# YOCO decoder step: FFNs, pooling, window attention and normalised outputs

A Trainium2 kernel in Tile, and a series of changes to it. Each change is traced through the code, then its result is given.

The kernel keeps eight transposed activation tiles `x[k]` of 520 token columns in SBUF and runs four FFNs over them, with pooling, a K and V projection and windowed attention between them. `Weights` brings weights in by DMA, and most fp32 operands are split into a high and a low F32R part so that three TensorE matmuls per term accumulate in PSUM. An FFN starts with plain tiles, whose `hooks` interleave the norm and the Strassen sums with the matmuls, and goes on with `strassen_tile`. `rstd_tok` and `rstd_all` turn the squares gathered in `acc` into the per-token factor `R`, which scales the gate results and the down projection. Dependencies follow the order in which the code traces accesses, and slots of a tag are reused once earlier readers have finished.

## The inputs

The reference program's inputs, by name, type and shape:

~~~text
x_prompt: float32 [1, 512, 1024]
x_sample: float32 [8, 1, 1024]
state_pool: float32 [1, 8, 15, 1024]
cache_k_win: float32 [8, 128, 4, 64]
cache_v_win: float32 [8, 128, 4, 64]
norm_g: float32 [2, 3, 1024]
ffn_w_gate: float32 [2, 2, 1024, 2816]
ffn_w_up: float32 [2, 2, 1024, 2816]
ffn_w_down: float32 [2, 2, 2816, 1024]
pool_w: float32 [1, 4, 256, 256]
pool_scale: float32 [1, 1024]
kv_norm_g: float32 [1024]
w_kv: float32 [1024, 512]
w_q: float32 [1, 1024, 1024]
w_o: float32 [1, 1024, 1024]
attn_sinks: float32 [1, 16]
final_norm_g: float32 [1024]
~~~

## The kernel

This version passes the check below. Parts that the changes do not touch are left out, as marked.

~~~python
import math
from contextlib import ExitStack
import numpy as np
import concourse.bass as bass
import concourse.tile as tile
from concourse import mybir
from concourse.masks import make_identity
from concourse._compat import with_exitstack
F32 = mybir.dt.float32
F32R = mybir.dt.float32r
I32 = mybir.dt.int32
AF = mybir.ActivationFunctionType
ALU = mybir.AluOpType
AX = mybir.AxisListType
P = 128
D = 1024
KT = 8
FF = 2816
SP = 512
NS = 8
TOK = SP + NS
TW = TOK + NS
H = TOK // 2
PARTS = (8, 8, 6)
LAG = 2
NPL = (2, 2, 2, 2)
HD = 64
NB = SP // P
WINS = (2, 4, 8, 16)
EPS = 1e-5
PAST = 2048
NEG = -1.0e30
C_MASK = 0
C_COS = C_MASK + 512
C_SIN = C_COS + TOK
C_SEL = C_SIN + TOK
C_AB = C_SEL + 32
C_END = C_AB + 2
B_G = 0
B_S = 512
B_T = 520
B_W = 776
def shape_constants():
    c = np.zeros((P, C_END), np.float32)
    q = np.arange(P)[:, None]
    j = np.arange(256)[None, :]
    ok = (j > q) & (j <= q + P)
    c[:, C_MASK : C_MASK + 256] = np.where(j <= q, 0.0, NEG)
    c[:, C_MASK + 256 : C_MASK + 512] = np.where(ok, 0.0, NEG)
    pos = np.concatenate([np.arange(SP), np.full(NS, PAST)]).astype(np.float32)
    inv = np.power(500000.0, -np.arange(8) * (2.0 / 16)).astype(np.float32)
    ang = (inv[:, None] * pos[None, :]).astype(np.float32).astype(np.float64)
# ... lines 53 to 78 left out
def rows(raw):
    return raw.rearrange("p k c -> p (k c)").rearrange("p (r k c) -> p r k c", r=2, k=KT)
class Weights:
    def __init__(self, nc, rawp, splp, chunks_ahead, ahead):
        self.nc, self.rawp, self.splp = nc, rawp, splp
        self.ca, self.ahead = chunks_ahead, ahead
        self.chunks, self.items = [], []
        self.nl = self.na = self.ns = self.ng = 0
        self.late = None
    def chunk(self, *dmas):
        self.chunks.append([list(dmas), None, None])
        return len(self.chunks) - 1
    def piece(self, ch, view):
        self.items.append([ch, view, None])
    def last(self):
        if self.late is not None:
            self.piece(*self.late)
            self.late = None
    def load(self, i):
        while self.nl <= min(i, len(self.chunks) - 1):
            self.begin(len(self.chunks[self.nl][0]))
            self.nl += 1
    def begin(self, n):
        c = self.chunks[self.nl]
        if c[1] is None:
            c[1] = self.rawp.tile([P, KT, 256], F32, tag="raw", name=f"raw{self.nl}")
        for f in c[0][:n]:
            f(c[1])
        c[0] = c[0][n:]
    def add_up(self, i):
        while self.na <= min(i, len(self.chunks) - 1):
            c = self.chunks[self.na]
            if c[2]:
                c[2](c[1])
            self.na += 1
    def sums(self, ch, again):
        G, V, tmp = self.nc.gpsimd, self.nc.vector, {}
        def blk(raw, r, c):
            return rows(raw)[:, r - 1, 4 * c - 4 : 4 * c, :]
        def loaded(raw):
            s1 = self.splp.tile([P, 4, P], F32, tag="S", name="S", bufs=4)
            tmp[1] = s1
            again(s1)
            G.dma_start(s1, blk(raw, 2, 2), accum_op=ALU.add)
            G.dma_start(blk(raw, 2, 1), blk(raw, 1, 1), accum_op=ALU.add)
        self.chunks[ch][2] = loaded
        def s2(raw):
            V.tensor_tensor(blk(raw, 1, 1), blk(raw, 1, 1), tmp[1], op=ALU.add)
            return blk(raw, 1, 1)
        def s4(raw):
            V.tensor_tensor(blk(raw, 1, 2), blk(raw, 1, 2), blk(raw, 1, 1), op=ALU.add)
            return blk(raw, 1, 2)
        self.piece(ch, lambda raw: blk(raw, 1, 1))
        self.piece(ch, lambda raw: tmp[1])
        self.last()
        self.piece(ch, s2)
        self.piece(ch, lambda raw: blk(raw, 1, 2))
        self.piece(ch, s4)
        self.piece(ch, lambda raw: blk(raw, 2, 1))
        self.late = (ch, lambda raw: blk(raw, 2, 2))
    def _split(self, i):
        nc = self.nc
        while self.ns <= min(i, len(self.items) - 1):
# ... lines 142 to 146 left out
            wh = self.splp.tile([P, 4, P], F32R, tag="wh", name="wh")
            wl = self.splp.tile([P, 4, P], F32R, tag="wl", name="wl")
# ... lines 149 to 159 left out
    def get(self):
        self._split(self.ng)
        w = self.items[self.ng][2]
        self.ng += 1
        return w
    def prefetch(self):
        self._split(self.ng - 1 + self.ahead)
@with_exitstack
def yoco_step(ctx, tc, ins, outs):
# ... lines 169 to 172 left out
    V, S, T = nc.vector, nc.scalar, nc.tensor
    cp = ctx.enter_context(tc.tile_pool(name="cp", bufs=1))
    big = ctx.enter_context(tc.tile_pool(name="big", bufs=8))
    rawp = ctx.enter_context(tc.tile_pool(name="rawp", bufs=3))
    splp = ctx.enter_context(tc.tile_pool(name="splp", bufs=6))
    psp = ctx.enter_context(tc.tile_pool(name="psp", bufs=4, space=bass.MemoryType.PSUM))
    cnt = [0]
    def duo():
        cnt[0] += 1
        return psp.tile([P, 2, 512], F32, tag="ps", name=f"ps{cnt[0]}")
    def ps():
        return duo()[:, 0, :]
    def pair(tags, shape, dtype=F32R):
        return tuple(big.tile(shape, dtype, tag=t, name=t) for t in tags)
    XX, TT, HH = ("xh", "xl"), ("th", "tl"), ("hh", "hl")
    def split(dst, src, scale=None):
        hi, lo = dst
        if scale is None:
            S.activation(hi, src, AF.Copy)
            V.tensor_tensor(lo, src, hi.bitcast(F32), op=ALU.subtract)
        else:
            S.activation(hi, src, AF.Copy, scale=scale)
            V.scalar_tensor_tensor(lo, src, scale, hi.bitcast(F32), op0=ALU.mult, op1=ALU.subtract)
    def later(ins):
        return tc.keep_in_program_order(ins)
    W = Weights(nc, rawp, splp, 2, 5)
    def ld(dst, src):
        return lambda raw: later(nc.sync.dma_start(dst(raw), src))
    def plain(ch, kt, col):
        n = (kt + 1) // 2
        for k0, k1 in ((0, n), (n, kt)):
            W.piece(ch, lambda raw, k0=k0, k1=k1: raw[:, k0:k1, col : col + P])
            W.last()
# ... lines 206 to 273 left out
                W.piece(ch, lambda raw, m=m: half(raw)[:, :, m * P : (m + 1) * P])
    plan_ffn(1, 1)
    ident = cp.tile([P, P], F32, name="ident")
    make_identity(nc, ident)
    ones = cp.tile([P, P], F32, name="ones")
    V.memset(ones, 1.0)
    acc = cp.tile([P, TW], F32, name="acc")
    V.memset(acc[:, TOK:], 0.0)
    x = [cp.tile([P, TOK], F32, name=f"x{k}") for k in range(KT)]
    gT = cp.tile([P, 72], F32, name="gT")
    def gcol(n, k):
        return gT[:, n * 8 + k : n * 8 + k + 1]
    N_KV, N_FIN, N_PS = 6, 7, 8
    r_tok = cp.tile([P, 8], F32, name="r_tok")
    R = cp.tile([P, TOK], F32, name="R")
    def hcols(t, hf):
        return t[:, hf * H : (hf + 1) * H]
    def halves(t):
        return t.rearrange("p (h c) -> p h c", h=2)
    def square(k, pool, tag, order=lambda ins: ins):
        sq = pool.tile([P, TOK], F32, tag=tag, name="sq", bufs=1 if tag == "rp0" else 2)
        S.activation(sq, x[k], AF.Square)
        if k == 0:
            order(V.tensor_copy(acc[:, :TOK], sq))
        else:
            order(V.tensor_tensor(acc[:, :TOK], acc[:, :TOK], sq, op=ALU.add))
    pss_ = [None]
    nsb = [4]
    def rstd_tok():
        pss_[0] = duo()
        pss = pss_[0][:, 0, :]
        for t in range(5):
            lo = t * P if t < 4 else 400
            T.matmul(pss[:, t : t + 1], acc[:, lo : lo + P], ones[:, 0:1], start=True, stop=True)
        v = cp.tile([P, 5], F32, tag="nv", name="nv")
        y = cp.tile([P, 5], F32, tag="ny", name="ny")
        t1 = cp.tile([P, 5], F32, tag="nt", name="nt")
        V.tensor_scalar(v, pss[:, :5], 1.0 / D, EPS, op0=ALU.mult, op1=ALU.add)
        V.tensor_scalar(y.bitcast(I32), v.bitcast(I32), 1, None, op0=ALU.arith_shift_right)
        V.tensor_scalar(y.bitcast(I32), y.bitcast(I32), -1.0, float(0x5F3759DF), op0=ALU.mult, op1=ALU.add)
        for it in range(3):
            V.tensor_tensor(t1, y, y, op=ALU.mult)
            V.scalar_tensor_tensor(t1, t1, -0.5, v, op0=ALU.mult, op1=ALU.mult)
            o = r_tok[:, :5] if it == 2 else y
            V.scalar_tensor_tensor(o, t1, 1.5, y, op0=ALU.add, op1=ALU.mult)
    def rstd_all(pool):
        dg2 = pool.tile([P, NS], F32, tag="dg2", name="dg2", bufs=1)
        pr, pr2 = pss_[0][:, 1, :], pss_[0][:, 0, 8 : 8 + NS]
        for t in range(4):
            dg = pool.tile([P, P], F32, tag="dg", name="dg", bufs=4)
            V.tensor_scalar(dg, ident, r_tok[:, t : t + 1], None, op0=ALU.mult)
            T.matmul(pr[:, t * P : (t + 1) * P], ones, dg, start=True, stop=True)
        V.tensor_scalar(dg2, ident[:, 112:120], r_tok[:, 4:5], None, op0=ALU.mult)
        T.matmul(pr2, ones, dg2, start=True, stop=True)
        S.copy(R[:, :SP], pr)
        S.copy(R[:, SP:], pr2)
    def terms(w, xx):
        return ((w[0], xx[0]), (w[0], xx[1]), (w[1], xx[0]))
    def mm(w, kk, mov, banks, first, last, halves=(0, 1)):
        for i, (a, b) in enumerate(terms(w, mov)):
            for hf in halves:
                T.matmul(
                    banks[:, hf, :H],
                    a[:, kk, :],
                    hcols(b, hf),
                    start=(first and i == 0),
                    stop=(last and i == 2),
                )
    def mm_tile(mov, banks, prefetch=True):
        nk = len(mov)
        n = (nk + 1) // 2
        for k0, k1 in ((0, n), (n, nk)):
            w = W.get()
            if prefetch:
                W.prefetch()
            for k in range(k0, k1):
                mm(w, k - k0, mov[k], banks, k == 0, k == nk - 1)
    def product(mov, bank, more=False):
        w = W.get()
        W.prefetch()
        for kk in range(4):
            for i, (a, b) in enumerate(terms(w, mov[kk])):
                T.matmul(
                    bank[:, :H],
                    a[:, kk, :],
                    b,
                    start=(not more and kk == 0 and i == 0),
                    stop=(kk == 3 and i == 2),
                    skip_group_check=more,
                )
    def hidden(g, hs):
        hp = pair(hs.tags, [P, TOK])
        split(hp, g)
        hs.append(hp)
    class Hidden(list):
        def __init__(self, tags):
            self.tags = tags
    def plain_tile(tmp, mov, hs, hooks):
        pg, pu = duo(), duo()
        for k0 in (0, 4):
            for banks in (pg, pu):
                w = W.get()
                W.prefetch()
                for k in range(k0, k0 + 4):
                    mm(w, k - k0, mov[k], banks, k == 0, k == KT - 1)
                if hooks:
                    hooks.pop(0)()
        g = tmp.tile([P, TOK], F32, tag="g", name="g")
        t = tmp.tile([P, TOK], F32, tag="t", name="t")
        V.tensor_tensor(halves(g), pg[:, :, :H], halves(R), op=ALU.mult)
        S.activation(t, g, AF.Silu)
        V.scalar_tensor_tensor(halves(g), pu[:, :, :H], -1.0, halves(t), op0=ALU.mult, op1=ALU.mult)
        hidden(g, hs)
    unfinished = []
    def finish():
        if unfinished:
            unfinished.pop()()
    def strassen_tile(tmp, xx, tt, hs):
        B = lambda src, ks, hf: [tuple(hcols(z, hf) for z in src[k]) for k in ks]
        lo, up = range(4), range(4, 8)
        g = tmp.tile([P, TOK], F32, tag="g", name="g")
        t = tmp.tile([P, TOK], F32, tag="t", name="t")
        sa = tmp.tile([P, TOK], F32, tag="sa", name="sa")
        sb = tmp.tile([P, H], F32, tag="sb", name="sb", bufs=nsb[0])
        a, c = duo()[:, 0, :], duo()
        product(B(xx, lo, 0), a)
        S.copy(hcols(sa, 0), a[:, :H])
        product(B(tt, lo, 0), c[:, 1, :])
        S.copy(sb, c[:, 1, :H])
        finish()
        product(B(tt, lo, 1), a, True)
        S.copy(hcols(sa, 1), a[:, :H])
        product(B(xx, up, 0), c[:, 0, :])
        product(B(xx, up, 1), c[:, 1, :], True)
        V.tensor_tensor(halves(g), halves(sa), c[:, :, :H], op=ALU.add)
        V.tensor_tensor(g, g, R, op=ALU.mult)
        S.activation(t, g, AF.Silu)
        product(B(tt, up, 0), a, True)
        V.tensor_tensor(sb, sb, a[:, :H], op=ALU.add)
        def rest():
            V.tensor_tensor(hcols(g, 1), sb, hcols(t, 1), op=ALU.mult)
            product(B(tt, up, 1), a, True)
            V.tensor_tensor(hcols(g, 0), a[:, :H], hcols(t, 0), op=ALU.mult)
            hidden(g, hs)
        unfinished.append(rest)
    def sums(tmp, n, tt):
        for k in range(4):
            xa = tmp.tile([P, TOK], F32, tag="sa", name="xa")
            xb = tmp.tile([P, TOK], F32, tag="sa", name="xb")
            for kk, xn in ((k, xa), (k + 4, xb)):
                S.activation(xn, x[kk], AF.Copy, scale=gcol(n, kk))
            t12 = tmp.tile([P, TOK], F32, tag="sb", name="t12", bufs=nsb[0])
            t34 = tmp.tile([P, TOK], F32, tag="sb", name="t34", bufs=nsb[0])
            b11, b12, b21, b22 = hcols(xa, 0), hcols(xa, 1), hcols(xb, 0), hcols(xb, 1)
            t1, t2, t3, t4 = hcols(t12, 0), hcols(t12, 1), hcols(t34, 0), hcols(t34, 1)
            V.tensor_tensor(t1, b11, b12, op=ALU.subtract)
            V.scalar_tensor_tensor(t2, t1, -1.0, b22, op0=ALU.mult, op1=ALU.subtract)
            tt[k] = pair(TT, [P, TOK])
            split(tt[k], t12)
            yield
            V.tensor_tensor(t3, b22, b12, op=ALU.subtract)
            V.scalar_tensor_tensor(t4, t2, -1.0, b21, op0=ALU.mult, op1=ALU.subtract)
            tt[k + 4] = pair(TT, [P, TOK])
            split(tt[k + 4], t34)
            yield
    def ffn(fi, tmp, mov, hooks, tt, tags, after, before_last=None):
        j = 0
        for pi, n in enumerate(PARTS):
            last = pi == len(PARTS) - 1
            hs = Hidden(tags)
            for _ in range(n):
                if j < NPL[fi]:
                    plain_tile(tmp, mov, hs, hooks)
                else:
                    while hooks:
                        hooks.pop(0)()
                    strassen_tile(tmp, mov, tt, hs)
                j += 1
            nk = (n + 1) // 2
            for m0 in range(0, KT, 2):
                banks = {m: duo() for m in (m0, m0 + 1)}
                if m0 == 0:
                    late = []
                    for m in (0, 1):
                        for k0, k1 in ((0, nk), (nk, n)):
                            w = W.get()
                            for k in range(k0, min(k1, n - 1)):
                                mm(w, k - k0, hs[k], banks[m], k == 0, False)
                            finish()
                        late.append((w, m))
                    for w, m in late:
                        mm(w, n - 1 - nk, hs[n - 1], banks[m], False, True)
                    W.prefetch()
                for m in (m0, m0 + 1):
                    if m0:
                        mm_tile(hs, banks[m])
                    u = tmp.tile([P, TOK], F32, tag="sb", name="u", bufs=nsb[0])
                    V.tensor_tensor(halves(u), banks[m][:, :, :H], halves(R), op=ALU.mult)
                    V.scalar_tensor_tensor(x[m], u, -0.5, x[m], op0=ALU.mult, op1=ALU.add)
                    if last:
                        if before_last is not None:
                            next(before_last, None)
                        after(m)
    def ff_pool():
        return tc.tile_pool(name="ff", bufs=2)
    def deferred(n, tmp, tag, tags, lst, w=TOK):
        def f(k):
            z = pair(tags, [P, w])
            split(tuple(a[:, :TOK] for a in z), x[k], gcol(n, k))
            lst.append(z)
            square(k, tmp, tag)
        return f
    def start_hooks(tmp, n, tt):
        steps = sums(tmp, n, tt)
        step = lambda: next(steps, None)
        return [step, rstd_tok, lambda: rstd_all(tmp)] + [step] * 8
    mov1 = []
    with ff_pool() as tmp:
        grow = tmp.tile([72, P], F32, tag="g", name="grow")
        nc.scalar.dma_start(grow[0:48, :], norm_g.rearrange("l n (k p) -> (l n k) p", p=P))
        xs = [big.tile([NS, 512], F32, tag=t, name="xs") for t in HH]
        for i in range(2):
# ... lines 496 to 499 left out
        sinks = cp.tile([P, 64], F32, name="sinks")
        nsinks = cp.tile([P, 64], F32, name="nsinks")
        sink_s = cp.tile([P, 2], F32, name="sink_s")
        sraw = cp.tile([P, 16], F32, name="sraw")
        xv = x_prompt[0].rearrange("(b p) c -> p b c", p=P)
        xt = {}
        for c in range(4):
            for b2 in range(2):
                xt[c, b2] = big.tile([P, 2, 256], F32, tag=TT[b2], name="xt")
                eng = nc.scalar if b2 and c < 2 else nc.sync
                later(eng.dma_start(xt[c, b2], xv[:, 2 * b2 : 2 * b2 + 2, c * 256 : (c + 1) * 256]))
            if c in (0, 2):
                W.begin(2)
        W.load(2)
        mov0, tt = [], {}
        for k in range(KT):
            if k == 0:
# ... lines 517 to 538 left out
        sel = cp.tile([P, 34], F32, name="sel")
        sts = cp.tile([P, KT, NS], F32, name="sts")
        def pool_prep():
            wp3 = pool_w[0].rearrange("g (k p) c -> p (g k) c", p=P)
            def raw(shape, src):
                r = splp.tile(shape, F32, tag="S", name="pr", bufs=4)
                nc.scalar.dma_start(r, src)
                return r
            st = [raw([120, 512], state_pool[0, :, :, i * 512 : (i + 1) * 512].rearrange("b r c -> (b r) c")) for i in (0, 1)]
            nc.scalar.dma_start(sel, consts[:, C_SEL : C_SEL + 34])
            pst = ps()
            for k in range(KT):
                T.matmul(
                    pst[:, k * NS : (k + 1) * NS],
                    st[k // 4][:, (k % 4) * P : (k % 4 + 1) * P],
                    sel[:120, (k // 2) * NS : (k // 2 + 1) * NS],
                    start=True,
                    stop=True,
                )
            V.tensor_copy(sts, pst[:, : KT * NS].rearrange("p (k s) -> p k s", k=KT))
            yield
            raws = []
            for i in range(4):
                raws.append(raw([P, 2, 256], wp3[:, 2 * i : 2 * i + 2, :]))
            for i in range(4):
                prep["w", i] = pair(TT, [P, 2, 256])
                split(prep["w", i], raws[i])
                raws.append(raw([P, 512], bands[:, i, :512]))
                yield
            for i in range(4):
                G = big.tile([P, B_T], F32R, tag="th", name="G")
                S.activation(G[:, :512], raws[4 + i], AF.Copy)
                prep["G", i] = G
                raws.append(raw([P, B_W - 512], bands[:, i, 512:]))
            yield
            for i in range(4):
                S.activation(prep["G", i][:, 512:], raws[8 + i][:, : B_T - 512], AF.Copy)
                bt = big.tile([P, 2, 256], F32R, tag="tl", name="bt")
                split((bt[:, 0, :], bt[:, 1, :]), raws[8 + i][:, B_T - 512 :])
                prep["T", i] = bt
                if i % 2:
                    yield
        ffn(0, tmp, mov0, start_hooks(tmp, 0, tt), tt, HH, deferred(1, tmp, "g", XX, mov1, TW), pool_prep())
    with tc.tile_pool(name="pm", bufs=2) as pm:
        for k in range(KT):
            split(tuple(z[:, TOK:TW] for z in mov1[k]), sts[:, k, :])
        tok0 = (0, 128, 256, 384, 400)
        r5 = pm.tile([P, 1], F32, name="r5", bufs=1)
        def zt(gi):
            pd = duo()
            banks = [pd[:, 0, :], pd[:, 1, :], ps()]
            wh, wl = prep["w", gi]
            views = []
            for tau in range(5):
                o = banks[tau // 2][:, (tau % 2) * 256 : (tau % 2) * 256 + 256]
                views.append(o)
                n = 0
                for kk in range(2):
                    xh, xl = mov1[2 * gi + kk]
                    s = slice(tok0[tau], tok0[tau] + P)
                    for a, b in ((xh, wh), (xh, wl), (xl, wh)):
                        T.matmul(o, a[:, s], b[:, kk, :], start=(n == 0), stop=(n == 5))
                        n += 1
            return views
        def zt_evac(views):
            zh = pm.tile([P, 5, 256], F32R, tag="zh", name="zh")
            zl = pm.tile([P, 5, 256], F32R, tag="zl", name="zl")
            for tau in range(5):
                split((zh[:, tau, :], zl[:, tau, :]), views[tau], r_tok[:, tau : tau + 1] if tau < 4 else r5)
            return zh, zl
        def band(gi, zz):
            zh, zl = zz
            Gt, (th, tl) = prep["G", gi], (prep["T", gi][:, 0, :], prep["T", gi][:, 1, :])
            G = lambda c: Gt[:, B_G + c : B_G + c + 256]
# ... lines 613 to 641 left out
        hx = pm.tile([P, KT, P], F32, name="hx", bufs=1)
# ... lines 643 to 658 left out
        for m in range(KT):
            square(m, pm, "sq", later)
        for a in range(2):
            pt = ps()
            for k in range(4):
                T.transpose(pt[:120, k * P : (k + 1) * P], hx[:, a * 4 + k, 0:120], ident)
            hrow = splp.tile([120, 512], F32, tag="S", name="hrow", bufs=4)
            S.activation(hrow, pt[:120, :], AF.Copy, scale=r_tok[:120, 4:5])
            cols = slice(a * 512, (a + 1) * 512)
            nc.gpsimd.dma_start(pool_prompt[0, 0, :, cols], hrow[97:112, :])
            nc.gpsimd.dma_start(pool_sample[0, :, 14, cols], hrow[112:120, :])
    movk = []
    with ff_pool() as tmp:
        later(nc.sync.dma_start(pool_sample[0, :, 0:14, :], state_pool[0, :, 1:15, :]))
        for dst, src in ((k_win_s, cache_k), (v_win_s, cache_v)):
            later(
                nc.sync.dma_start(
                    dst[:, 0:127].rearrange("b s g d -> b s (g d)"), src[:, 1:128].rearrange("b s g d -> b s (g d)")
                )
            )
        later(nc.sync.dma_start(sraw, attn_sinks.broadcast_to([P, 16])))
        for b in range(NS):
            later(nc.sync.dma_start(sink_s[b * 16 : (b + 1) * 16, 0:1], attn_sinks.rearrange("l h -> h l")))
        tt = {}
        ffn(1, tmp, mov2, start_hooks(tmp, 2, tt), tt, HH, deferred(N_KV, tmp, "g", XX, movk))
    kvs = ExitStack()
    kvp = kvs.enter_context(tc.tile_pool(name="kvp", bufs=1))
    kT = [kvp.tile([P, TOK], F32, tag="kT", name=f"kT{g}", bufs=2) for g in range(2)]
    vtok = kvp.tile([P, NB, 256], F32, name="vtok")
    knew = kvp.tile([NS, 256], F32, name="knew")
    vnew = kvp.tile([NS, 256], F32, name="vnew")
    swap = [i + 8 if i < 8 else i - 8 if i < 16 else i for i in range(32)]
    def rope(out, banks, cosr, sinr, pool, tags):
        n = 1 if tags[0] == "rp0" else 2
        raw = pool.tile([P, TOK], F32, tag=tags[0], name="rp0", bufs=n)
        sw = pool.tile([P, TOK], F32, tag=tags[1], name="rp1", bufs=n)
        S.copy(halves(raw), banks[:, :, :H])
        V.tensor_tensor(halves(out), banks[:, :, :H], halves(cosr), op=ALU.mult)
        V.stream_shuffle(sw, raw, swap)
        V.tensor_tensor(sw, sw, sinr, op=ALU.mult)
        V.tensor_tensor(out, out, sw, op=ALU.add)
    mov4 = []
    nsb[0] = 3
    with ff_pool() as tmp:
        s4 = sinks.rearrange("p (g i b e) -> p g i b e", g=2, i=4, b=4)
        sr = sraw.rearrange("p (g e i) -> p g i e", g=2, e=2)
        for b in range(4):
            for g in range(2):
                V.tensor_copy(s4[:, g, :, b, :], sr[:, g])
        V.tensor_scalar(nsinks, sinks, -1.0, None, op0=ALU.mult)
        V.tensor_scalar(sink_s[:, 1:2], sink_s[:, 0:1], -1.0, None, op0=ALU.mult)
        cs = rawp.tile([P, 2, TOK], F32, tag="raw", name="cs")
        nc.scalar.dma_start(cs.rearrange("p a t -> p (a t)"), consts[:, C_COS : C_COS + 2 * TOK])
        def kv_pass(after):
            banks = [duo() for _ in range(2)]
            for k0 in (0, 4):
                ws = [W.get(), W.get()]
                W.prefetch()
                for k in range(k0, k0 + 4):
                    for w, bk in zip(ws, banks):
                        mm(w, k - k0, movk[k], bk, k == 0, k == KT - 1)
                    after(k)
            return banks
        def during_k(k):
            if k == 1:
                rstd_tok()
            if k == 3:
                rstd_all(tmp)
        mov3, tt = [], {}
        steps = sums(tmp, 3, tt)
        def during_v(k):
            mov3.append(pair(HH, [P, TOK]))
            split(mov3[k], x[k], gcol(3, k))
            if k >= 4:
                next(steps)
# ... lines 734 to 739 left out
        vT = [tmp.tile([P, TOK], F32, tag="g", name="vT") for g in range(2)]
        for g in range(2):
            V.tensor_tensor(halves(vT[g]), vb[g][:, :, :H], halves(R), op=ALU.mult)
        def outputs():
            win = tmp.tile([P, 256], F32, tag="t", name="win")
            pk = ps()
            for g in range(2):
                T.transpose(pk[:, g * P : (g + 1) * P], kT[g][:, 384:512], ident)
                T.transpose(pk[:NS, 256 + g * P : 256 + (g + 1) * P], kT[g][:, SP:], ident)
            S.copy(win, pk[:, :256])
            S.copy(knew, pk[:NS, 256:512])
            nc.gpsimd.dma_start(k_win_p[0].rearrange("s g d -> s (g d)"), win)
            nc.gpsimd.dma_start(k_win_s[:, 127].rearrange("b g d -> b (g d)"), knew)
            for b2 in range(2):
                pv = ps()
                for b in (2 * b2, 2 * b2 + 1):
                    for g in range(2):
                        o = (b % 2) * 256 + g * P
                        T.transpose(pv[:, o : o + P], vT[g][:, b * P : (b + 1) * P], ident)
                S.copy(vtok[:, 2 * b2 : 2 * b2 + 2, :], pv.rearrange("p (b c) -> p b c", b=2))
            nc.gpsimd.dma_start(v_win_p[0].rearrange("s g d -> s (g d)"), vtok[:, 3, :])
            pvs = ps()
            for g in range(2):
                T.transpose(pvs[:NS, g * P : (g + 1) * P], vT[g][:, SP:], ident)
            S.copy(vnew, pvs[:NS, :256])
            nc.gpsimd.dma_start(v_win_s[:, 127].rearrange("b g d -> b (g d)"), vnew)
        step = lambda: next(steps, None)
        hooks = [step, outputs] + [step] * 4
        ffn(2, tmp, mov3, hooks, tt, XX, deferred(4, tmp, "g", HH, mov4))
    nsb[0] = 4
    mov5, mov6 = [], []
    with tc.tile_pool(name="at", bufs=2) as at:
        cst = at.tile([P, 512], F32, name="cst", bufs=1)
        nc.scalar.dma_start(cst, consts[:, C_MASK : C_MASK + 512])
        cosq, sinq = pair(XX, [P, TOK], F32)
        nc.scalar.dma_start(cosq, consts[:, C_COS : C_COS + TOK])
        nc.scalar.dma_start(sinq, consts[:, C_SIN : C_SIN + TOK])
        kc = rawp.tile([P, NS, 256], F32, tag="raw", name="kc")
        vc = [splp.tile([P, 2, 256], F32, tag="S", name="vc", bufs=4) for _ in range(4)]
# ... lines 779 to 783 left out
        qz = at.tile([P, 2, 2, 4, NS], F32, name="qz", bufs=1)
        nc.gpsimd.memset(qz, 0.0)
        oS = at.tile([P, KT, NS], F32, name="oS", bufs=1)
        oT = [big.tile([P, SP], F32, tag="th", name="oT") for t in range(KT)]
        kk, vv = [], []
        for g in range(2):
            kk.append(pair(("tl", "tl"), [P, SP]))
            split(kk[g], kT[g][:, :SP])
        for b2 in range(2):
            vv.append(pair(("tl", "tl"), [P, 2, 256]))
            split(vv[b2], vtok[:, 2 * b2 : 2 * b2 + 2, :])
        def q_half(banks, k0):
            w = W.get()
            W.prefetch()
            for k in range(k0, k0 + 4):
                mm(w, k - k0, mov4[k], banks, k == 0, k == KT - 1)
        def q_evac(t, banks):
            qT = at.tile([P, TOK], F32, tag="qT", name="qT", bufs=1)
            rope(qT, banks, cosq, sinq, at, ("rp0", "rp1"))
            qq = pair(XX, [P, SP])
            split(qq, qT[:, :SP])
            for e in range(2):
                rows = slice(e * 64, e * 64 + 64)
                V.tensor_copy(qz[rows, t // 4, e, t % 4, :], qT[rows, SP:])
            return qq
        class Unit:
            def __init__(self, t, h):
                self.t, self.h = t, h
                self.bs = (2 * h, 2 * h + 1)
# ... lines 813 to 827 left out
            def softmax(self):
                c0 = self.t * 8 + self.h * 4
                mx, nm, es, den = (at.tile([P, 4], F32, tag=n, name=n) for n in ("mx", "nm", "es", "den"))
                self.sms = []
                for bi, b in enumerate(self.bs):
                    if (2 * self.t + self.h) % 3 < 2:
                        sm = at.tile([P, 512], F32, tag="sm", name="sm", bufs=4)
                    else:
                        sm = kvp.tile([P, TOK], F32, tag="kT", name="sm", bufs=2)
# ... lines 837 to 862 left out
            def turn(self):
                self.pts = []
                both = duo()
                for bi, b in enumerate(self.bs):
                    kts = (0,) if b == 0 else (0, 1)
                    pt = both[:, bi, :]
                    for kt in kts:
                        for e in range(2):
                            T.transpose(
                                pt[:, kt * 256 + e * P : kt * 256 + (e + 1) * P],
                                self.sms[bi][:, e * 256 + kt * P : e * 256 + (kt + 1) * P],
                                ident,
                            )
                    n = len(kts) * 256
                    pp = pair(XX, [P, 512])
                    split(tuple(z[:, :n] for z in pp), pt[:, :n])
                    self.pts.append(pp)
            def values(self):
                gp = self.t // 4
                po = ps()
                for bi, b in enumerate(self.bs):
# ... lines 884 to 886 left out
                    for kt in kts:
# ... lines 888 to 891 left out
                        for a, p_ in ((vh, pth), (vl, pth), (vh, ptl)):
                            T.matmul(
# ... lines 894 to 896 left out
                                start=(n == 0),
                                stop=(n == 3 * len(kts) - 1),
                            )
                            n += 1
                po3 = po.rearrange("p (b e q) -> p b e q", b=2, e=2)
                for e in range(2):
                    rows = slice(e * 64, e * 64 + 64)
                    dst = oT[self.t][rows, self.bs[0] * P : (self.bs[1] + 1) * P].rearrange("p (b q) -> p b q", b=2)
                    S.copy(dst, po3[rows, :, e, :])
        qb, qq = {}, {}
        def q_part(t, h):
            if h == 0:
                qb[t] = duo()
            q_half(qb[t], 4 * h)
        for h in (0, 1):
            q_part(0, h)
        rstd_tok()
        q_part(1, 0)
        rstd_all(at)
        q_part(1, 1)
        for tab in (cosq, sinq):
            V.scalar_tensor_tensor(tab, tab, 0.125, R, op0=ALU.mult, op1=ALU.mult)
        for h in (0, 1):
            q_part(2, h)
        qq[0] = q_evac(0, qb[0])
# ... lines 922 to 926 left out
        prT = at.tile([P, P], F32, name="prT", bufs=1)
        def turn_keys(b):
            pk = ps()
            for g in range(2):
                T.transpose(pk[:, g * P : (g + 1) * P], kc[:, b, g * P : (g + 1) * P], ident)
            S.copy(kc[:, b, :], pk[:, :256])
        def sample_scores(pd, bs):
            for b in bs:
                for g in range(2):
                    c0 = b * 16 + g * 8
                    T.matmul(
                        pd[:, 0, c0 : c0 + 8],
                        kc[:, b, g * P : (g + 1) * P],
                        qz[:, g, :, :, b],
                        start=True,
                        stop=True,
                    )
        def sample_softmax(pd):
            sT = at.tile([P, P], F32, name="sT", bufs=1)
            V.tensor_copy(sT, pd[:, 0, :P])
            T.transpose(pd[:, 1, :P], sT, ident)
            smx = at.tile([P, 4], F32, name="smx", bufs=1)
            pr = at.tile([P, P], F32, name="pr", bufs=1)
# ... lines 950 to 956 left out
            return pr
        def sample_values(pd, pr, bs):
            if bs[0] == 0:
                T.transpose(pd[:, 0, :P], pr, ident)
# ... lines 961 to 979 left out
        def o_split():
            t = len(mov5)
            z = pair(HH, [P, TOK])
            split(tuple(a[:, :SP] for a in z), oT[t])
            mov5.append(z)
        def o_samples(t):
            split(tuple(a[:, SP:TOK] for a in mov5[t]), oS[:, t, :])
        parts = {}
        def o_part(m, k0, halves_=(0, 1), after=None):
            if m not in parts:
                parts[m] = duo(), W.get()
                W.prefetch()
            bank, w = parts[m]
            for k in range(k0, k0 + 4):
                mm(w, k - k0, mov5[k], bank, k == k0, k == k0 + 3, halves_)
            if halves_[-1] == 1:
                V.tensor_tensor(halves(x[m]), bank[:, :, :H], halves(x[m]), op=ALU.add)
                del parts[m]
                if after is not None:
                    after(m)
# ... lines 1000 to 1040 left out
    with ff_pool() as tmp:
        tt, yt = {}, {}
        def turn(k, xg):
            pd = duo()
            pa, pb = pd[:, 0, :], pd[:, 1, :]
            for t in range(4):
                T.transpose(pa[:, t * P : (t + 1) * P], xg[:, t * P : (t + 1) * P], ident)
            T.transpose(pb[:120, :P], xg[:, 400:520], ident)
            for t in range(5):
                n = P if t < 4 else 120
                if k % 4 == 0:
                    yt[t, k // 4] = big.tile([P, 512], F32, tag=XX[k // 4], name="yt")
                dst = yt[t, k // 4][:n, (k % 4) * P : (k % 4 + 1) * P]
                src = pa[:, t * P : (t + 1) * P] if t < 4 else pb[:120, :P]
                if t % 2:
                    S.copy(dst, src)
                else:
                    V.tensor_copy(dst, src)
        waiting = []
        def final_after(k):
            square(k, tmp, "g")
            xg = tmp.tile([P, TOK], F32, tag="t", name="xg")
            S.activation(xg, x[k], AF.Copy, scale=gcol(N_FIN, k))
            if waiting:
                turn(*waiting.pop())
            waiting.append((k, xg))
        ffn(3, tmp, mov6, start_hooks(tmp, 5, tt), tt, HH, final_after)
        turn(*waiting.pop())
        rstd_tok()
        for t in range(5):
            n = P if t < 4 else 120
            for a in range(2):
                y = yt[t, a][:n, :]
                if a:
                    S.activation(y, y, AF.Copy, scale=r_tok[:n, t : t + 1])
                else:
                    V.tensor_scalar(y, y, r_tok[:n, t : t + 1], None, op0=ALU.mult)
                cols = slice(a * 512, (a + 1) * 512)
                eng = nc.sync if a else nc.scalar
                if t < 4:
                    eng.dma_start(y_prompt[0, t * P : (t + 1) * P, cols], y)
                else:
                    eng.dma_start(y_sample[:, 0, cols], yt[t, a][112:120, :])
_INS = ['x_prompt', 'x_sample', 'state_pool', 'cache_k_win', 'cache_v_win', 'norm_g', 'ffn_w_gate', 'ffn_w_up',
        'ffn_w_down', 'pool_w', 'pool_scale', 'kv_norm_g', 'w_kv', 'w_q', 'w_o', 'attn_sinks', 'final_norm_g']
_OUTS = [((1, 512, 1024), 'float32'), ((8, 1, 1024), 'float32'), ((1, 1, 15, 1024), 'float32'),
         ((1, 8, 15, 1024), 'float32'), ((1, 128, 4, 64), 'float32'), ((1, 128, 4, 64), 'float32'),
         ((8, 128, 4, 64), 'float32'), ((8, 128, 4, 64), 'float32')]
def kernel(**inputs):
# ... lines 1090 to 1097 left out
    for name, a in given.items():
        arrays[f"in_{name}_dram"] = a
        args.append(nc.dram_tensor(f"in_{name}_dram", a.shape, mybir.dt.from_np(a.dtype), kind="ExternalInput").ap())
    outs = []
    for i, (shape, dtype) in enumerate(_OUTS):
        dt = mybir.dt.from_np(np.dtype(dtype))
        outs.append(nc.dram_tensor(f"out_{i}_dram", shape, dt, kind="ExternalOutput").ap())
# ... lines 1105 to 1109 left out
~~~

## The check

Each version is built for the chip and then run in the instruction-level simulator with its race detector on. The run must end, and the outputs must be finite and agree with the reference within bounds. A version can fail by a data race (a PSUM bank conflict among them), a semaphore race, a deadlock, NaN or inf, wrong values, a read of memory that it has not written, or a refusal by the build. The simulator fills memory that was never written with NaN and refuses most reads of bytes that still belong to an earlier tile. Tile gives a tile its slot at its first write; tiles of one tag take their slots in the order in which the code first writes them, while other ready work may be reordered; a deadlock over slots is found when the kernel is built.

## Change 1, to the kernel above

~~~diff
--- before.py
+++ after.py
@@ -23,7 +23,7 @@
 H = TOK // 2
 PARTS = (8, 8, 6)
 LAG = 2
-NPL = (2, 2, 2, 2)
+NPL = (3, 2, 2, 2)
 HD = 64
 NB = SP // P
 WINS = (2, 4, 8, 16)
@@ -308,7 +308,7 @@
         v = cp.tile([P, 5], F32, tag="nv", name="nv")
         y = cp.tile([P, 5], F32, tag="ny", name="ny")
         t1 = cp.tile([P, 5], F32, tag="nt", name="nt")
-        V.tensor_scalar(v, pss[:, :5], 1.0 / D, EPS, op0=ALU.mult, op1=ALU.add)
+        later(V.tensor_scalar(v, pss[:, :5], 1.0 / D, EPS, op0=ALU.mult, op1=ALU.add))
         V.tensor_scalar(y.bitcast(I32), v.bitcast(I32), 1, None, op0=ALU.arith_shift_right)
         V.tensor_scalar(y.bitcast(I32), y.bitcast(I32), -1.0, float(0x5F3759DF), op0=ALU.mult, op1=ALU.add)
         for it in range(3):
@@ -316,15 +316,13 @@
             V.scalar_tensor_tensor(t1, t1, -0.5, v, op0=ALU.mult, op1=ALU.mult)
             o = r_tok[:, :5] if it == 2 else y
             V.scalar_tensor_tensor(o, t1, 1.5, y, op0=ALU.add, op1=ALU.mult)
-    def rstd_all(pool):
-        dg2 = pool.tile([P, NS], F32, tag="dg2", name="dg2", bufs=1)
+    def rstd_all():
         pr, pr2 = pss_[0][:, 1, :], pss_[0][:, 0, 8 : 8 + NS]
         for t in range(4):
-            dg = pool.tile([P, P], F32, tag="dg", name="dg", bufs=4)
-            V.tensor_scalar(dg, ident, r_tok[:, t : t + 1], None, op0=ALU.mult)
-            T.matmul(pr[:, t * P : (t + 1) * P], ones, dg, start=True, stop=True)
-        V.tensor_scalar(dg2, ident[:, 112:120], r_tok[:, 4:5], None, op0=ALU.mult)
-        T.matmul(pr2, ones, dg2, start=True, stop=True)
+            T.matmul(
+                pr[:, t * P : (t + 1) * P], r_tok[:, t : t + 1].broadcast_to([P, P]), ident, start=True, stop=True
+            )
+        T.matmul(pr2, r_tok[:, 4:5].broadcast_to([P, P]), ident[:, 112:120], start=True, stop=True)
         S.copy(R[:, :SP], pr)
         S.copy(R[:, SP:], pr2)
     def terms(w, xx):
@@ -368,6 +366,11 @@
     class Hidden(list):
         def __init__(self, tags):
             self.tags = tags
+    copied, there = [], [False]
+    def known():
+        there[0] = True
+        while copied:
+            copied.pop(0)()
     def plain_tile(tmp, mov, hs, hooks):
         pg, pu = duo(), duo()
         for k0 in (0, 4):
@@ -380,10 +383,20 @@
                     hooks.pop(0)()
         g = tmp.tile([P, TOK], F32, tag="g", name="g")
         t = tmp.tile([P, TOK], F32, tag="t", name="t")
-        V.tensor_tensor(halves(g), pg[:, :, :H], halves(R), op=ALU.mult)
-        S.activation(t, g, AF.Silu)
-        V.scalar_tensor_tensor(halves(g), pu[:, :, :H], -1.0, halves(t), op0=ALU.mult, op1=ALU.mult)
-        hidden(g, hs)
+        if not there[0]:
+            S.copy(halves(g), pg[:, :, :H])
+            S.copy(halves(t), pu[:, :, :H])
+            def rest():
+                V.tensor_tensor(g, g, R, op=ALU.mult)
+                S.activation(g, g, AF.Silu)
+                V.scalar_tensor_tensor(g, t, -1.0, g, op0=ALU.mult, op1=ALU.mult)
+                hidden(g, hs)
+            copied.append(rest)
+        else:
+            V.tensor_tensor(halves(g), pg[:, :, :H], halves(R), op=ALU.mult)
+            S.activation(t, g, AF.Silu)
+            V.scalar_tensor_tensor(halves(g), pu[:, :, :H], -1.0, halves(t), op0=ALU.mult, op1=ALU.mult)
+            hidden(g, hs)
     unfinished = []
     def finish():
         if unfinished:
@@ -426,7 +439,7 @@
             t34 = tmp.tile([P, TOK], F32, tag="sb", name="t34", bufs=nsb[0])
             b11, b12, b21, b22 = hcols(xa, 0), hcols(xa, 1), hcols(xb, 0), hcols(xb, 1)
             t1, t2, t3, t4 = hcols(t12, 0), hcols(t12, 1), hcols(t34, 0), hcols(t34, 1)
-            V.tensor_tensor(t1, b11, b12, op=ALU.subtract)
+            later(V.tensor_tensor(t1, b11, b12, op=ALU.subtract))
             V.scalar_tensor_tensor(t2, t1, -1.0, b22, op0=ALU.mult, op1=ALU.subtract)
             tt[k] = pair(TT, [P, TOK])
             split(tt[k], t12)
@@ -483,10 +496,18 @@
             lst.append(z)
             square(k, tmp, tag)
         return f
-    def start_hooks(tmp, n, tt):
+    def start_hooks(tmp, n, tt, late):
         steps = sums(tmp, n, tt)
         step = lambda: next(steps, None)
-        return [step, rstd_tok, lambda: rstd_all(tmp)] + [step] * 8
+        there[0] = False
+        none = lambda: None
+        def norm():
+            rstd_tok()
+            step()
+        def norm_all():
+            rstd_all()
+            known()
+        return [none] * late + [norm, none, norm_all] + [step] * 7
     mov1 = []
     with ff_pool() as tmp:
         grow = tmp.tile([72, P], F32, tag="g", name="grow")
@@ -578,7 +599,7 @@
                 prep["T", i] = bt
                 if i % 2:
                     yield
-        ffn(0, tmp, mov0, start_hooks(tmp, 0, tt), tt, HH, deferred(1, tmp, "g", XX, mov1, TW), pool_prep())
+        ffn(0, tmp, mov0, start_hooks(tmp, 0, tt, 2), tt, HH, deferred(1, tmp, "g", XX, mov1, TW), pool_prep())
     with tc.tile_pool(name="pm", bufs=2) as pm:
         for k in range(KT):
             split(tuple(z[:, TOK:TW] for z in mov1[k]), sts[:, k, :])
@@ -680,7 +701,7 @@
         for b in range(NS):
             later(nc.sync.dma_start(sink_s[b * 16 : (b + 1) * 16, 0:1], attn_sinks.rearrange("l h -> h l")))
         tt = {}
-        ffn(1, tmp, mov2, start_hooks(tmp, 2, tt), tt, HH, deferred(N_KV, tmp, "g", XX, movk))
+        ffn(1, tmp, mov2, start_hooks(tmp, 2, tt, 2), tt, HH, deferred(N_KV, tmp, "g", XX, movk))
     kvs = ExitStack()
     kvp = kvs.enter_context(tc.tile_pool(name="kvp", bufs=1))
     kT = [kvp.tile([P, TOK], F32, tag="kT", name=f"kT{g}", bufs=2) for g in range(2)]
@@ -693,7 +714,7 @@
         raw = pool.tile([P, TOK], F32, tag=tags[0], name="rp0", bufs=n)
         sw = pool.tile([P, TOK], F32, tag=tags[1], name="rp1", bufs=n)
         S.copy(halves(raw), banks[:, :, :H])
-        V.tensor_tensor(halves(out), banks[:, :, :H], halves(cosr), op=ALU.mult)
+        V.tensor_tensor(out, raw, cosr, op=ALU.mult)
         V.stream_shuffle(sw, raw, swap)
         V.tensor_tensor(sw, sw, sinr, op=ALU.mult)
         V.tensor_tensor(out, out, sw, op=ALU.add)
@@ -723,7 +744,7 @@
             if k == 1:
                 rstd_tok()
             if k == 3:
-                rstd_all(tmp)
+                rstd_all()
         mov3, tt = [], {}
         steps = sums(tmp, 3, tt)
         def during_v(k):
@@ -912,7 +933,7 @@
             q_part(0, h)
         rstd_tok()
         q_part(1, 0)
-        rstd_all(at)
+        rstd_all()
         q_part(1, 1)
         for tab in (cosq, sinq):
             V.scalar_tensor_tensor(tab, tab, 0.125, R, op0=ALU.mult, op1=ALU.mult)
@@ -1064,7 +1085,7 @@
             if waiting:
                 turn(*waiting.pop())
             waiting.append((k, xg))
-        ffn(3, tmp, mov6, start_hooks(tmp, 5, tt), tt, HH, final_after)
+        ffn(3, tmp, mov6, start_hooks(tmp, 5, tt, 1), tt, HH, final_after)
         turn(*waiting.pop())
         rstd_tok()
         for t in range(5):
~~~

It gives the first FFN a third plain tile, builds R from matmuls on a broadcast r_tok, and lets a plain tile copy its PSUM out and finish later through copied and known. Two things are to be checked: whether every read of R in plain_tile or rest follows rstd_all's write for that norm, and whether the matmuls of r_tok against ident put each token's factor into its column of R.

`start_hooks` with `late` equal to 2 returns 12 hooks: two `none`, `norm`, `none`, `norm_all`, then seven `step`. `plain_tile` pops four, so in the first two FFNs tile 0 ends with `there[0]` False, copies `pg` and `pu` into `g` and `t`, and leaves `rest` in `copied`. Tile 1's first hook runs `rstd_all`, whose two `S.copy` calls write `R`, and only then `known`, which runs that `rest`. Later tiles see True. With `late` equal to 1, `norm_all` is tile 0's fourth hook, ahead of its evacuation. The third FFN keeps True and has its `R` from `during_k`. Every read follows its write, and the early copies free PSUM without needing `R`.

The Trainium skill, page "TensorE: Matmul & The Clock Gate", gives a matmul as `lhsT.T @ rhs`. With `r_tok` column t repeated over the stationary columns and `ident` moving, element [m, n] is r_tok[n, t] on every partition m, in column t*128+n, which is that token. For group 4, starting at token 400, `ident[:, 112:120]` picks tokens 512 to 519 for `R[:, SP:]`. The columns are right.

Verdict: it passes the check.

Result: the version passed the check.

## Change 2, to the kernel above

~~~diff
--- before.py
+++ after.py
@@ -23,7 +23,7 @@
 H = TOK // 2
 PARTS = (8, 8, 6)
 LAG = 2
-NPL = (2, 2, 2, 2)
+NPL = (3, 2, 2, 2)
 HD = 64
 NB = SP // P
 WINS = (2, 4, 8, 16)
@@ -277,6 +277,8 @@
     make_identity(nc, ident)
     ones = cp.tile([P, P], F32, name="ones")
     V.memset(ones, 1.0)
+    means = cp.tile([P, P], F32, name="means")
+    V.memset(means, 1.0 / D)
     acc = cp.tile([P, TW], F32, name="acc")
     V.memset(acc[:, TOK:], 0.0)
     x = [cp.tile([P, TOK], F32, name=f"x{k}") for k in range(KT)]
@@ -297,11 +299,11 @@
             order(V.tensor_copy(acc[:, :TOK], sq))
         else:
             order(V.tensor_tensor(acc[:, :TOK], acc[:, :TOK], sq, op=ALU.add))
-    pss_ = [None]
     nsb = [4]
+    def nb(tag):
+        return nsb[0] if tag == "sb" else 1 if tag.startswith("rp") else 2
     def rstd_tok():
-        pss_[0] = duo()
-        pss = pss_[0][:, 0, :]
+        pss = ps()
         for t in range(5):
             lo = t * P if t < 4 else 400
             T.matmul(pss[:, t : t + 1], acc[:, lo : lo + P], ones[:, 0:1], start=True, stop=True)
@@ -316,17 +318,17 @@
             V.scalar_tensor_tensor(t1, t1, -0.5, v, op0=ALU.mult, op1=ALU.mult)
             o = r_tok[:, :5] if it == 2 else y
             V.scalar_tensor_tensor(o, t1, 1.5, y, op0=ALU.add, op1=ALU.mult)
-    def rstd_all(pool):
-        dg2 = pool.tile([P, NS], F32, tag="dg2", name="dg2", bufs=1)
-        pr, pr2 = pss_[0][:, 1, :], pss_[0][:, 0, 8 : 8 + NS]
-        for t in range(4):
-            dg = pool.tile([P, P], F32, tag="dg", name="dg", bufs=4)
-            V.tensor_scalar(dg, ident, r_tok[:, t : t + 1], None, op0=ALU.mult)
-            T.matmul(pr[:, t * P : (t + 1) * P], ones, dg, start=True, stop=True)
-        V.tensor_scalar(dg2, ident[:, 112:120], r_tok[:, 4:5], None, op0=ALU.mult)
-        T.matmul(pr2, ones, dg2, start=True, stop=True)
-        S.copy(R[:, :SP], pr)
-        S.copy(R[:, SP:], pr2)
+    def rstd_all(pool, tags):
+        v = pool.tile([P, TOK], F32, tag=tags[0], name="v", bufs=nb(tags[0]))
+        y = pool.tile([P, TOK], F32, tag=tags[1], name="y", bufs=nb(tags[1]))
+        pss = duo()
+        for hf in range(2):
+            T.matmul(pss[:, hf, :H], means, hcols(acc, hf), start=True, stop=True)
+        later(V.tensor_scalar(halves(v), pss[:, :, :H], EPS, None, op0=ALU.add))
+        S.activation(y, v, AF.Sqrt)
+        V.scalar_tensor_tensor(v, v, -0.5, y, op0=ALU.mult, op1=ALU.mult)
+        V.tensor_tensor(v, v, y, op=ALU.mult)
+        return V.scalar_tensor_tensor(R, v, 1.5, y, op0=ALU.add, op1=ALU.mult)
     def terms(w, xx):
         return ((w[0], xx[0]), (w[0], xx[1]), (w[1], xx[0]))
     def mm(w, kk, mov, banks, first, last, halves=(0, 1)):
@@ -426,7 +428,7 @@
             t34 = tmp.tile([P, TOK], F32, tag="sb", name="t34", bufs=nsb[0])
             b11, b12, b21, b22 = hcols(xa, 0), hcols(xa, 1), hcols(xb, 0), hcols(xb, 1)
             t1, t2, t3, t4 = hcols(t12, 0), hcols(t12, 1), hcols(t34, 0), hcols(t34, 1)
-            V.tensor_tensor(t1, b11, b12, op=ALU.subtract)
+            later(V.tensor_tensor(t1, b11, b12, op=ALU.subtract))
             V.scalar_tensor_tensor(t2, t1, -1.0, b22, op0=ALU.mult, op1=ALU.subtract)
             tt[k] = pair(TT, [P, TOK])
             split(tt[k], t12)
@@ -486,7 +488,7 @@
     def start_hooks(tmp, n, tt):
         steps = sums(tmp, n, tt)
         step = lambda: next(steps, None)
-        return [step, rstd_tok, lambda: rstd_all(tmp)] + [step] * 8
+        return [lambda: None, lambda: rstd_all(tmp, ("sb", "sb"))] + [step] * 8
     mov1 = []
     with ff_pool() as tmp:
         grow = tmp.tile([72, P], F32, tag="g", name="grow")
@@ -721,9 +723,7 @@
             return banks
         def during_k(k):
             if k == 1:
-                rstd_tok()
-            if k == 3:
-                rstd_all(tmp)
+                rstd_all(tmp, ("sb", "sb"))
         mov3, tt = [], {}
         steps = sums(tmp, 3, tt)
         def during_v(k):
@@ -910,9 +910,8 @@
             q_half(qb[t], 4 * h)
         for h in (0, 1):
             q_part(0, h)
-        rstd_tok()
+        rstd_all(at, ("rp0", "rp1"))
         q_part(1, 0)
-        rstd_all(at)
         q_part(1, 1)
         for tab in (cosq, sinq):
             V.scalar_tensor_tensor(tab, tab, 0.125, R, op0=ALU.mult, op1=ALU.mult)
~~~

It computes R for all tokens from a matmul of means with acc, an AF.Sqrt activation and three vector operations, without r_tok, and gives the first FFN a third plain tile. Two things are to be checked: whether v and y can take their "sb", "rp0" and "rp1" slots without deadlock, and whether the three operations on v and y leave the reciprocal root of mean square plus EPS in R.

`rstd_all` writes `v`, then `y`, and their last reader is the write of `R` in the same call. Under "sb" `nb` returns `nsb[0]`, 4 slots or 3, and two are taken. Under "rp0" and "rp1" it returns 1, and each tag takes one tile; `q_evac` asks for those tags after the call. Nothing that frees these slots waits on a later tile, so there is no deadlock.

Let m be the mean square plus `EPS`. The matmul with `means` and the added `EPS` leave m in `v`, and `S.activation(y, v, AF.Sqrt)` puts the root of m, not its reciprocal, in `y`. Then `v` becomes -0.5·m·y, next -0.5·m·y² = -0.5·m², and `R` is (1.5 - 0.5·m²)·√m. At m = 4 that is -13 where 0.5 is wanted.

`R` scales gate and `u`, so an FFN's term is off by a factor of the order of 26² = 676 at m = 4, and for large m it grows as m⁶. Added to `x`, it feeds the next norm. Once this passes fp32's range, `R`, which is the same on every partition, makes a token's column nonfinite in all 128 partitions, and the activations reading `x[0]` in `split` and `square` become nonfinite.

Verdict: it produces NaN or inf.

Result: the version produced NaN or inf.

~~~text
NonfiniteError: dt.float32@x0_81_set:[[520, 128], [1, 520]]_acted has 128 nonfinite elements, 0.19230769230769232%
~~~

## Change 3, to the kernel above

~~~diff
--- before.py
+++ after.py
@@ -23,7 +23,7 @@
 H = TOK // 2
 PARTS = (8, 8, 6)
 LAG = 2
-NPL = (2, 2, 2, 2)
+NPL = (3, 2, 2, 2)
 HD = 64
 NB = SP // P
 WINS = (2, 4, 8, 16)
@@ -277,6 +277,8 @@
     make_identity(nc, ident)
     ones = cp.tile([P, P], F32, name="ones")
     V.memset(ones, 1.0)
+    means = cp.tile([P, P], F32, name="means")
+    V.memset(means, 1.0 / D)
     acc = cp.tile([P, TW], F32, name="acc")
     V.memset(acc[:, TOK:], 0.0)
     x = [cp.tile([P, TOK], F32, name=f"x{k}") for k in range(KT)]
@@ -297,11 +299,11 @@
             order(V.tensor_copy(acc[:, :TOK], sq))
         else:
             order(V.tensor_tensor(acc[:, :TOK], acc[:, :TOK], sq, op=ALU.add))
-    pss_ = [None]
     nsb = [4]
+    def nb(tag):
+        return nsb[0] if tag == "sb" else 1 if tag.startswith("rp") else 2
     def rstd_tok():
-        pss_[0] = duo()
-        pss = pss_[0][:, 0, :]
+        pss = ps()
         for t in range(5):
             lo = t * P if t < 4 else 400
             T.matmul(pss[:, t : t + 1], acc[:, lo : lo + P], ones[:, 0:1], start=True, stop=True)
@@ -316,17 +318,17 @@
             V.scalar_tensor_tensor(t1, t1, -0.5, v, op0=ALU.mult, op1=ALU.mult)
             o = r_tok[:, :5] if it == 2 else y
             V.scalar_tensor_tensor(o, t1, 1.5, y, op0=ALU.add, op1=ALU.mult)
-    def rstd_all(pool):
-        dg2 = pool.tile([P, NS], F32, tag="dg2", name="dg2", bufs=1)
-        pr, pr2 = pss_[0][:, 1, :], pss_[0][:, 0, 8 : 8 + NS]
-        for t in range(4):
-            dg = pool.tile([P, P], F32, tag="dg", name="dg", bufs=4)
-            V.tensor_scalar(dg, ident, r_tok[:, t : t + 1], None, op0=ALU.mult)
-            T.matmul(pr[:, t * P : (t + 1) * P], ones, dg, start=True, stop=True)
-        V.tensor_scalar(dg2, ident[:, 112:120], r_tok[:, 4:5], None, op0=ALU.mult)
-        T.matmul(pr2, ones, dg2, start=True, stop=True)
-        S.copy(R[:, :SP], pr)
-        S.copy(R[:, SP:], pr2)
+    def rstd_all(pool, tags):
+        v = pool.tile([P, TOK], F32, tag=tags[0], name="v", bufs=nb(tags[0]))
+        y = pool.tile([P, TOK], F32, tag=tags[1], name="y", bufs=nb(tags[1]))
+        pss = duo()
+        for hf in range(2):
+            T.matmul(pss[:, hf, :H], means, hcols(acc, hf), start=True, stop=True)
+        later(V.tensor_scalar(halves(v), pss[:, :, :H], EPS, None, op0=ALU.add))
+        S.activation(y, v, AF.Abs_reciprocal_sqrt)
+        V.scalar_tensor_tensor(v, v, -0.5, y, op0=ALU.mult, op1=ALU.mult)
+        V.tensor_tensor(v, v, y, op=ALU.mult)
+        return V.scalar_tensor_tensor(R, v, 1.5, y, op0=ALU.add, op1=ALU.mult)
     def terms(w, xx):
         return ((w[0], xx[0]), (w[0], xx[1]), (w[1], xx[0]))
     def mm(w, kk, mov, banks, first, last, halves=(0, 1)):
@@ -426,7 +428,7 @@
             t34 = tmp.tile([P, TOK], F32, tag="sb", name="t34", bufs=nsb[0])
             b11, b12, b21, b22 = hcols(xa, 0), hcols(xa, 1), hcols(xb, 0), hcols(xb, 1)
             t1, t2, t3, t4 = hcols(t12, 0), hcols(t12, 1), hcols(t34, 0), hcols(t34, 1)
-            V.tensor_tensor(t1, b11, b12, op=ALU.subtract)
+            later(V.tensor_tensor(t1, b11, b12, op=ALU.subtract))
             V.scalar_tensor_tensor(t2, t1, -1.0, b22, op0=ALU.mult, op1=ALU.subtract)
             tt[k] = pair(TT, [P, TOK])
             split(tt[k], t12)
@@ -486,7 +488,7 @@
     def start_hooks(tmp, n, tt):
         steps = sums(tmp, n, tt)
         step = lambda: next(steps, None)
-        return [step, rstd_tok, lambda: rstd_all(tmp)] + [step] * 8
+        return [lambda: None, lambda: rstd_all(tmp, ("sb", "sb"))] + [step] * 8
     mov1 = []
     with ff_pool() as tmp:
         grow = tmp.tile([72, P], F32, tag="g", name="grow")
@@ -721,9 +723,7 @@
             return banks
         def during_k(k):
             if k == 1:
-                rstd_tok()
-            if k == 3:
-                rstd_all(tmp)
+                rstd_all(tmp, ("sb", "sb"))
         mov3, tt = [], {}
         steps = sums(tmp, 3, tt)
         def during_v(k):
@@ -910,9 +910,8 @@
             q_half(qb[t], 4 * h)
         for h in (0, 1):
             q_part(0, h)
-        rstd_tok()
+        rstd_all(at, ("rp0", "rp1"))
         q_part(1, 0)
-        rstd_all(at)
         q_part(1, 1)
         for tab in (cosq, sinq):
             V.scalar_tensor_tensor(tab, tab, 0.125, R, op0=ALU.mult, op1=ALU.mult)
~~~

It computes R for all tokens from a matmul of means with acc, an AF.Abs_reciprocal_sqrt activation and three vector operations, without r_tok, and gives the first FFN a third plain tile. Two things are to be checked: whether y and the operations after it leave the reciprocal root in R within the bounds, and whether v and y can take their "sb", "rp0" and "rp1" slots without deadlock.

`means` holds 1/1024 everywhere, and the two matmuls take columns 0 to 259 and 260 to 519 of `acc`, all of them written by `square`. Each partition of `pss` thus holds every token's mean square, and `v` is m, that mean plus `EPS`, always positive. The Trainium skill, page "ScalarE: Activation LUTs", says table results are not fp32-exact, so let `y` be (1 + e)/√m. The next two operations make `v` equal to -0.5·(1 + e)², and the last gives (1 - 1.5·e² - 0.5·e³)/√m. A relative error of 1e-3 becomes about 1.5e-6, so `R` is the reciprocal root. It is written at tile 0's second hook, before the evacuation that follows the fourth.

`v` and `y` are last read by the write of `R` in the same call. Tag "sb" has 4 slots, or 3 with `nsb[0] = 3`, and two are needed. Tags "rp0" and "rp1" have one slot each and take one tile each; `q_evac`, which calls `rope` on them, comes later. No release depends on a later tile, so the slots suffice.

Verdict: it passes the check.

Result: the version passed the check.

## Change 4, on top of change 1

~~~diff
--- before.py
+++ after.py
@@ -366,12 +366,11 @@
     class Hidden(list):
         def __init__(self, tags):
             self.tags = tags
-    copied, there = [], [False]
+    copied = []
     def known():
-        there[0] = True
         while copied:
             copied.pop(0)()
-    def plain_tile(tmp, mov, hs, hooks):
+    def plain_tile(tmp, mov, hs, hooks, early):
         pg, pu = duo(), duo()
         for k0 in (0, 4):
             for banks in (pg, pu):
@@ -383,7 +382,7 @@
                     hooks.pop(0)()
         g = tmp.tile([P, TOK], F32, tag="g", name="g")
         t = tmp.tile([P, TOK], F32, tag="t", name="t")
-        if not there[0]:
+        if early:
             S.copy(halves(g), pg[:, :, :H])
             S.copy(halves(t), pu[:, :, :H])
             def rest():
@@ -393,6 +392,7 @@
                 hidden(g, hs)
             copied.append(rest)
         else:
+            known()
             V.tensor_tensor(halves(g), pg[:, :, :H], halves(R), op=ALU.mult)
             S.activation(t, g, AF.Silu)
             V.scalar_tensor_tensor(halves(g), pu[:, :, :H], -1.0, halves(t), op0=ALU.mult, op1=ALU.mult)
@@ -444,22 +444,23 @@
             tt[k] = pair(TT, [P, TOK])
             split(tt[k], t12)
             yield
-            V.tensor_tensor(t3, b22, b12, op=ALU.subtract)
+            later(V.tensor_tensor(t3, b22, b12, op=ALU.subtract))
             V.scalar_tensor_tensor(t4, t2, -1.0, b21, op0=ALU.mult, op1=ALU.subtract)
             tt[k + 4] = pair(TT, [P, TOK])
             split(tt[k + 4], t34)
             yield
-    def ffn(fi, tmp, mov, hooks, tt, tags, after, before_last=None):
+    def ffn(fi, tmp, mov, hooks, tt, tags, after, before_last=None, early=True):
         j = 0
         for pi, n in enumerate(PARTS):
             last = pi == len(PARTS) - 1
             hs = Hidden(tags)
             for _ in range(n):
                 if j < NPL[fi]:
-                    plain_tile(tmp, mov, hs, hooks)
+                    plain_tile(tmp, mov, hs, hooks, early and j < 2 and len(hooks) > 7)
                 else:
                     while hooks:
                         hooks.pop(0)()
+                    known()
                     strassen_tile(tmp, mov, tt, hs)
                 j += 1
             nk = (n + 1) // 2
@@ -499,15 +500,11 @@
     def start_hooks(tmp, n, tt, late):
         steps = sums(tmp, n, tt)
         step = lambda: next(steps, None)
-        there[0] = False
         none = lambda: None
         def norm():
             rstd_tok()
             step()
-        def norm_all():
-            rstd_all()
-            known()
-        return [none] * late + [norm, none, norm_all] + [step] * 7
+        return [none] * late + [norm, none, rstd_all] + [step] * 7
     mov1 = []
     with ff_pool() as tmp:
         grow = tmp.tile([72, P], F32, tag="g", name="grow")
@@ -786,7 +783,7 @@
             nc.gpsimd.dma_start(v_win_s[:, 127].rearrange("b g d -> b (g d)"), vnew)
         step = lambda: next(steps, None)
         hooks = [step, outputs] + [step] * 4
-        ffn(2, tmp, mov3, hooks, tt, XX, deferred(4, tmp, "g", HH, mov4))
+        ffn(2, tmp, mov3, hooks, tt, XX, deferred(4, tmp, "g", HH, mov4), early=False)
     nsb[0] = 4
     mov5, mov6 = [], []
     with tc.tile_pool(name="at", bufs=2) as at:
~~~

It replaces the there flag with an early argument computed from j and len(hooks), and calls known before a non-early plain tile's evacuation and before each Strassen tile. Two things are to be checked: whether rstd_all has written R before any rest that known runs reads it, and whether tags "g" and "t", with two slots each, suffice for the tiles held in copied and the next tile.

`len(hooks)` is read when `plain_tile` is called, before its four pops. In the first two FFNs it is 12 for tile 0 and 8 for tile 1, so both are early. Tile 0 pops `none`, `none`, `norm`, `none`; tile 1 pops `rstd_all` and three `step`. `known` comes next in tile 2's evacuation in the first FFN, and after the hook loop before the first `strassen_tile` in the second. In the last FFN the counts are 11 and 7, so only tile 0 is early; it pops `rstd_all` fourth, and tile 1 calls `known`. The third FFN passes `early=False`. Each `rest` is thus traced after the write of `R`.

At most two tiles sit in `copied`, holding two "g" and two "t" slots. Tile 2 calls `tmp.tile` before `known`, but a slot is given at the first write, and that is the multiply after `known`. By then both `rest` calls and their `hidden` splits, the last readers, are traced and wait on nothing from tile 2. `pop(0)` also keeps `hs` in tile order. Two slots suffice.

Verdict: it passes the check.

Result: the version passed the check.

## Change 5, on top of change 4

~~~diff
--- before.py
+++ after.py
@@ -366,10 +366,6 @@
     class Hidden(list):
         def __init__(self, tags):
             self.tags = tags
-    copied = []
-    def known():
-        while copied:
-            copied.pop(0)()
     def plain_tile(tmp, mov, hs, hooks, early):
         pg, pu = duo(), duo()
         for k0 in (0, 4):
@@ -385,18 +381,14 @@
         if early:
             S.copy(halves(g), pg[:, :, :H])
             S.copy(halves(t), pu[:, :, :H])
-            def rest():
-                V.tensor_tensor(g, g, R, op=ALU.mult)
-                S.activation(g, g, AF.Silu)
-                V.scalar_tensor_tensor(g, t, -1.0, g, op0=ALU.mult, op1=ALU.mult)
-                hidden(g, hs)
-            copied.append(rest)
+            V.tensor_tensor(g, g, R, op=ALU.mult)
+            S.activation(g, g, AF.Silu)
+            V.scalar_tensor_tensor(g, t, -1.0, g, op0=ALU.mult, op1=ALU.mult)
         else:
-            known()
             V.tensor_tensor(halves(g), pg[:, :, :H], halves(R), op=ALU.mult)
             S.activation(t, g, AF.Silu)
             V.scalar_tensor_tensor(halves(g), pu[:, :, :H], -1.0, halves(t), op0=ALU.mult, op1=ALU.mult)
-            hidden(g, hs)
+        hidden(g, hs)
     unfinished = []
     def finish():
         if unfinished:
@@ -456,11 +448,10 @@
             hs = Hidden(tags)
             for _ in range(n):
                 if j < NPL[fi]:
-                    plain_tile(tmp, mov, hs, hooks, early and j < 2 and len(hooks) > 7)
+                    plain_tile(tmp, mov, hs, hooks, early and j < 2)
                 else:
                     while hooks:
                         hooks.pop(0)()
-                    known()
                     strassen_tile(tmp, mov, tt, hs)
                 j += 1
             nk = (n + 1) // 2
~~~

It removes copied and known, so that an early plain tile copies its PSUM out and then applies R, Silu and hidden at once, and early depends only on j and the argument. Two things are to be checked: whether the copies into g and t release pg and pu in time for later duo tiles, and whether rstd_all's write of R precedes each early tile's multiply by R in program order.

`S.copy(halves(g), pg[:, :, :H])` and `S.copy(halves(t), pu[:, :, :H])` read only PSUM and need no `R`. In the first FFN tile 0's `pg` and `pu`, the duo of `rstd_tok` and tile 1's `pg` fill the four "ps" slots. Tile 1's `pu` can take a slot that tile 0's copies release, so the PSUM side holds.

In the version it starts from, `start_hooks(tmp, 0, tt, 2)` lists `none`, `none`, `norm`, `none`, `rstd_all`, then seven `step`. Tile 0 of the first FFN pops the first four. Its evacuation then runs `V.tensor_tensor(g, g, R, op=ALU.mult)`, while `rstd_all` is the fifth hook, popped by tile 1. `norm` has filled `r_tok` but not `R`.

Dependencies follow the traced order, so the later `S.copy(R[:, :SP], pr)` must wait for this read; the read waits for no write of `R`. `R` comes from `cp` and `rstd_all` is its writer, so tile 0 multiplies by bytes never written. The second FFN's tile 0 would likewise take an earlier norm's factors, but the first FFN comes earlier.

Verdict: it reads memory that it has not written, or goes out of bounds.

Result: the version read memory that it had not written, or went out of bounds.

~~~text
RuntimeError: Attempt to read data for sbuf tensor R_89 (id: 19) accessed memory that's uninitialized
~~~
